# A change to a kernel

A Trainium2 kernel in raw Bass. Each change is traced through the code before it is run; then its result is given, and at the end why.

## The inputs

From the reference program:

~~~python
D_MODEL = 1024
BATCH = 1
SEQ = 256
DEPTH = 2
FOX_HEADS = 8
FOX_HEAD_DIM = 64
MLA_HEADS = 8
MLA_Q_RANK = 256
MLA_KV_RANK = 128
MLA_NOPE_DIM = 64
MLA_ROPE_DIM = 32
MLA_V_DIM = 64
ROPE_THETA = 10000.0
DN_HEADS = 8
DN_HEAD_DIM = 64
DN_CONV_WIDTH = 4
DN_CHUNK = 64
D_FF = 2816
Q_BLOCK = 128
N_BRANCH = 3
NORM_EPS = 1e-6
FOX_WIDTH = FOX_HEADS * FOX_HEAD_DIM
MLA_QK_DIM = MLA_NOPE_DIM + MLA_ROPE_DIM
MLA_WIDTH = MLA_HEADS * MLA_V_DIM
DN_WIDTH = DN_HEADS * DN_HEAD_DIM
IN_WIDTHS = (FOX_WIDTH, FOX_WIDTH, FOX_WIDTH, FOX_HEADS,
             MLA_Q_RANK, MLA_KV_RANK, MLA_ROPE_DIM,
             DN_WIDTH, DN_WIDTH, DN_WIDTH, DN_WIDTH, DN_HEADS, DN_HEADS,
             N_BRANCH * D_MODEL)
N_IN = sum(IN_WIDTHS)
CTX_LEN = 256
GRID_W = 64
HEAD_DIM = 64
AXIS_DIM = HEAD_DIM // 2
ATTN_WIDTH = D_MODEL // 2
N_Q_HEADS = ATTN_WIDTH // HEAD_DIM
N_KV_HEADS = N_Q_HEADS // 4
KV_WIDTH = N_KV_HEADS * HEAD_DIM
FOURIER_WIDTH = D_MODEL // 4
FOURIER_GROUP = 64
def setup_inputs(seed=0):
    out = dict(first_inputs(seed))
    for name, value in second_inputs(seed + 1).items():
        if name != "x":
            out[name + "_2"] = value
    return out
def setup_inputs(seed=0):
    import zlib
    import numpy as np
    out = dict(_drawn_inputs(seed))
    spreads = {}
    factors = {'mla_q_norm': 3.885,
     'ctx_2': 3.888,
     'norm1_g_2': 8.0,
     'norm2_g_2': 4.58,
     'q_norm_g_2': 8.0,
     'k_norm_g_2': 8.0,
     'gmlp_v_g_2': 8.0,
     'b_spatial_2': 8.0}
    for name, (base, spread) in spreads.items():
        noise = np.random.default_rng([zlib.crc32(name.encode()), seed]).standard_normal(out[name].shape)
        drawn = base * np.exp(spread * noise) if base else spread * noise
        out[name] = jnp.asarray(drawn.astype(out[name].dtype))
    for name, factor in factors.items():
        out[name] = (out[name] * factor).astype(out[name].dtype)
    return out
~~~

## The kernel

This version passes the check below. Parts that the changes do not touch are left out, as marked.

~~~python
from contextlib import ExitStack
import numpy as np
import concourse.bass as bass
from concourse import mybir
F32 = mybir.dt.float32
BF16 = mybir.dt.bfloat16
I32 = mybir.dt.int32
ALU = mybir.AluOpType
ACT = mybir.ActivationFunctionType
AX_X = mybir.AxisListType.X
EXP_LN = "natural_log_exp_and_others"
P = 128
T = 256
# ... lines 14 to 76 left out
MUS = {"one": 2 * FFN_MU, "ctx": TWO_MU, "twoa": TWO_MU, "two": TWO_MU}
# ... lines 78 to 85 left out
    out, seen, at = {}, {}, 0
# ... lines 87 to 101 left out
def one_order():
# ... lines 103 to 106 left out
    def dz(quarter):
        return [("part", ("dz", 0, 1, quarter, quarter + 1))]
# ... lines 109 to 162 left out
    at, out, uses = 0, {}, [0, 0, 0]
# ... lines 164 to 195 left out
    def __init__(self, handle, counts, first=0):
        counts.setdefault("twoa", counts.get("two", 0))
        self.handle, self.counts, self.start, at = handle, counts, {}, first
# ... lines 199 to 201 left out
    def at(self, c, k):
        return self.handle, self.counts.get(c.sec, 0) * c.turn + (self.start[c.sec] + k)
# ... lines 204 to 206 left out
def build(nc, stream, x_in, ctx_in, cond, positions, vec1, vec2, bada, consts, tables, out):
    with ExitStack() as ctx:
        def sb(name, shape, dt=F32):
            return ctx.enter_context(nc.sbuf_tensor(name, shape, dt))
        def sem(name):
            return ctx.enter_context(nc.semaphore(name))
# ... lines 213 to 301 left out
        spot = ctx.enter_context(nc.psum_tensor("spots", [P, 6, 512], F32))
# ... lines 303 to 306 left out
        w_bank, v_bank = spot[:, 4, 0:T], spot[:, 5, 0:T]
# ... lines 308 to 315 left out
        p1_done, p2_done, p4_done, p5_done, p6_done, p7_done = (signal(f"product{i}_done", **MUS) for i in (1, 2, 4, 5, 6, 7))
        p3_done = signal("product3_done", SLOTS, **MUS)
        sums_made = signal("weight_sums_made", **{k: 4 * n for k, n in MUS.items()})
        c1_kept, u2_kept, u4_kept = (signal(f"{n}_kept", **MUS) for n in ("c1", "u2", "u4"))
        c11_made, c21_made = (signal(f"{n}_made", 1, **MUS) for n in ("c11", "c21"))
        c22_made = signal("c22_made", **MUS)
        x_taken = signal("chain_bank_taken", 2, **MUS)
        x_diffs = signal("input_differences_made", one=8, ctx=4, two=4)
# ... lines 324 to 428 left out
        def by_tokens(c, k):
            return c.sec == "one" and k < FFN_UP
# ... lines 431 to 444 left out
        def _(sp):
# ... lines 446 to 448 left out
            for signal_ in (*lin_taken, *spot_taken, spot_ready, c11_made, c21_made):
                sp.sem_inc(signal_.handle, 1)
            base = 0
            for sec, (turns, groups) in SECTIONS.items():
                keys_at, size = STREAM["kv"]
                keys_at = base + keys_at["kuv", 0]
                base += size if sec == "twoa" else 0
# ... lines 456 to 512 left out
                if turns == 1:
                    for n in range(len(groups)):
                        load(n, base, before(Place(sec), n))
                        if (sec, n) == ("twoa", 1):
                            load_keys()
                else:
                    for l in range(turns):
                        for n in range(len(groups)):
                            load(n, l * size + base, before(Place(sec, l), n))
                            if (sec, l, n) == ("one", 0, 1):
                                load_small()
                base += turns * size
# ... lines 525 to 582 left out
        def _(pe):
# ... lines 584 to 617 left out
                else:
                    pe.wait_ge(*res_sums.at(c, i + 1))
                if context or added_up(c, i):
                    late = ()
                elif i == 0 and c.sec != "one" and c.sec != "cload":
                    late = (4, 5, 6, 7)
                else:
                    late = (6, 7, 4, 5)
                if c.sec == "one" or i != 1:
                    mm = pe.matmul(banks[:, 0, 0:T], ones[:, :], ctx_part if context else part[:, :], start=True, stop=not late,
                                   skip_group_check=True)
                for n, kt in enumerate(late):
                    if c.sec == "load":
                        pe.wait_ge(*res_squares.at(c, 2))
                    elif c.sec == "cload":
                        pe.wait_ge(*res_squares.at(Place("one", DEPTH - 1), 9 + n // 2))
                    elif late[0] == 4:
                        pe.wait_ge(*res_squares.at(c, square_base(c, i) + 3 + n // 2))
                    else:
                        pe.wait_ge(*res_squares.at(c, square_base(c, i) + 2 + n // 2))
                    mm = pe.matmul(banks[:, 0, 0:T], ones[:, :], sq[:, kt, :], start=False, stop=(n == len(late) - 1),
                                   skip_group_check=True)
                mm.then_inc(spot_ready.handle, 1)
            def ada_sums(c, i):
                banks = free_spot(c, ("ada", i))
                pe.wait_ge(cond_made, 1)
                pe.wait_ge(*ada_loaded.at(c, 16 * (i + 1)))
                for kt in range(KD):
                    for q in range(4):
                        w = vqv[:, kt * 512:kt * 512 + 512].rearrange("p (m c) -> p m c", m=4)[:, :, 32 * q:32 * q + 32]
                        mm = pe.matmul(banks[32 * q:32 * q + 32, 0, 0:P], cond_s[:, kt, :], w, start=(kt == 0),
                                       stop=(kt == KD - 1))
                mm.then_inc(spot_ready.handle, 1)
            def multiply(c, which):
                count, up = MUS[c.sec] // len(MU_GROUP[c.sec]), mu_up(c)
                base = count * which
                norms = 2 * KD * which if c.sec == "one" else KD
                before = (which or c.sec != "one")
                pe.wait_ge(*lin_taken[0].at(c, halves[c.sec] if before else 0))
                if not (c.sec == "one" and which):
                    pe.wait_ge(*lin_taken[1].at(c, halves[c.sec] if before else 0))
                pe.wait_ge(*spot_taken[2].at(c, SPOT_USES[c.sec][2] if before else 0))
                def quarter(dst, weights, n, moving, first, rows_=False):
                    if rows_:
                        for kt in range(n):
                            mm = pe.matmul(dst.rearrange("p (m c) -> p m c", m=2), moving(kt), weights[:, :, kt, :], start=(first and kt == 0),
                                           stop=(kt == n - 1), skip_group_check=True)
                        return mm
                    for m in range(2):
                        for kt in range(n):
                            mm = pe.matmul(dst[:, m * P:m * P + P], weights[:, m, kt, :], moving(kt),
                                           start=(first and m == 0 and kt == 0), stop=(kt == n - 1), skip_group_check=True)
                    return mm
                def normed_tile(k, kt, tile):
                    if k == 0:
                        whole = kt >= 4 and c.sec == "one" and c.turn and not which
                        pe.wait_ge(*normed.at(c, norms + (KD if whole else kt + 1)))
                    return tile
                def raw(k):
                    n_group = MU_GROUP[c.sec][which] + k
                    opening = (c.sec, c.turn, n_group) == ("one", 0, 0)
                    if opening:
                        pe.wait_ge(piece_here[0], 16)
                    else:
                        pe.wait_ge(*loaded[n_group % SLOTS].at(c, loads_before(SECTIONS[c.sec][1], n_group) * 16))
                    (a11, a12, _, _), n = mu_quarters(c, which, k), mu_half(c, k)
                    moving = mu_moving(c, which, k)
                    if k >= up:
                        units = DOWN_HALF if c.sec == "one" else (2,) * 4
                        chunk = (k - up) % len(units)
                        pe.wait_ge(*hidden_made.at(c, up * which + sum(units[:chunk + 1])))
                    pe.wait_ge(*x_taken.at(c, base + k - 1))
                    if k == 1 and c.sec == "one" and which:
                        pe.wait_ge(*lin_taken[1].at(c, halves[c.sec]))
                    quarter(mu_bank(c, which, k), a11, n, lambda kt: normed_tile(k, kt, moving(kt)[0][:, 0:P]), True, by_tokens(c, k)
                            ).then_inc(p1_done.handle, 1)
                    if opening:
                        pe.wait_ge(piece_here[1], 16)
                    pe.wait_ge(*c11_made.at(c, base + k))
                    quarter(w_bank, a12, n, lambda kt: normed_tile(k, 4 + kt, moving(kt)[1][:, 0:P]), True, by_tokens(c, k)
# ... lines 698 to 718 stand in the diff
                def end(k):
# ... lines 720 to 725 stand in the diff
                    pe.wait_ge(*sums_made.at(c, 4 * (base + k) + 4))
                    quarter(mu_bank(c, which, k), a12, n, lambda kt: moving(kt)[1][:, P:T], False, by_tokens(c, k)
                            ).then_inc(p3_done.handle, 1)
                raw(0)
                for k in range(count):
                    middle(k)
                    if c.sec == "one" and k in ada_units(c, which):
                        ada_sums(c, ADAS * which + ada_units(c, which).index(k))
                    if (c.sec, k) == ("ctx", FINAL_SUM):
                        square_sums(c, 2)
                    if k + 1 < count:
                        raw(k + 1)
                    elif c.sec in ("ctx", "twoa"):
                        sum_begun(c)
                    end(k)
                if c.sec == "twoa" or (which and last_layer(c)):
                    pe.wait_ge(*c21_made.at(c, base + count))
                    square_sums(c, 2 if c.sec == "one" else 1)
                    if c.sec == "one":
                        square_sums(Place("cload"), 0)
            def plain(c, name, i, part):
                u, _ = unit(c, name, i, part)
                w = group(c, "uqkv" if name in UQKV else name, i)
                w = w[:, {"uk": 2048, "uv": 2560}.get(name, 0):]
                dst = free_unit(c, u)
                if name == "lat":
                    pe.wait_ge(*x_taken.at(c, FFN_MU - 1 + part))
                    for m in range(2):
                        for n, kt in enumerate((0, 1, 2, 3, 6, 7, 4, 5)):
                            if (part, m) == (0, 0):
                                pe.wait_ge(*normed.at(c, KD + n + 1))
                            col = kt * 512 + (2 * part + m) * P
                            mm = pe.matmul(dst[:, m * T:m * T + T], w[:, col:col + P], mix_in[:, kt, :], start=(n == 0),
                                           stop=(n == KD - 1))
                        if (part, m) == (0, 1):
                            pe.wait_ge(*c21_made.at(c, FFN_MU))
                            square_sums(c, 0)
                elif name == "fv":
                    for kt in range(KD):
                        mm = pe.matmul(dst, act[:, kt, part * P:part * P + P], w[:, kt * 512:kt * 512 + 512],
                                       start=(kt == 0), stop=(kt == KD - 1))
                elif name == "uv":
                    mm = pe.matmul(dst, latn[:, 2, part * P:part * P + P], w[:, 0:512], start=True, stop=True)
                else:
                    k, width, rhs = {"uq": (2, 1024, latn), "uk": (1, 512, latn[:, 2:3, :])}.get(name, (KD, 512, act))
                    if name == "uq" and part == 0:
                        pe.wait_ge(*lat_made.at(c, 1))
                    for m in range(2):
                        mm = product(dst[:, m * T:m * T + T], w, k, width, (2 * part + m) * P, rhs,
                                     (mix_normed, c, 0) if (name, part, m) == ("fq", 0, 0) else None)
                mm.then_inc(lin_ready.handle, 1)
            def dense_part(c, name, i, part, first, end):
                u, bank = unit(c, name, i, part)
                w = group(c, name, i)
                dst = lin[:, bank, :] if first else free_unit(c, u)
                for quarter in range(first, end):
                    m, k0 = quarter // 2, 4 * (quarter % 2)
                    for kt in range(k0, k0 + 4):
                        col = kt * 512 + (2 * part + m) * P
                        mm = pe.matmul(dst[:, m * T:m * T + T], w[:, col:col + P], act[:, kt, :], start=(kt == 0),
                                       stop=(kt == KD - 1), skip_group_check=True)
                if end == 4:
                    mm.then_inc(lin_ready.handle, 1)
            def latnorm(c):
                banks = free_spot(c, ("latnorm", 0))
                pe.wait_ge(*squares.at(c, 1))
                pe.matmul(banks[:, 0, 0:T], ones[:, :], sq[:, 0, :], start=True, stop=False)
                pe.matmul(banks[:, 0, 0:T], ones[:, :], sq[:, 1, :], start=False, stop=True)
                pe.matmul(banks[:, 0, T:2 * T], ones[:, :], sq[:, 2, :], start=True, stop=True
                          ).then_inc(spot_ready.handle, 1)
            def rows(c):
                banks = free_spot(c, ("rowcols", 0))
                pe.wait_ge(*rows_done.at(c, 1))
                for t in range(TT):
                    tok = slice(t * P, t * P + P)
                    pe.matmul(banks[:, 0, t * 48:t * 48 + 16], row[ROWA:ROWA + ROWS, 4, tok],
                              cst[ROWA:ROWA + ROWS, ROWA:ROWA + ROWS], start=True, stop=True)
                    pe.matmul(banks[:, 0, t * 48 + 16:t * 48 + 32], row[ROWA:ROWA + ROWS, 5, tok],
                              cst[ROWA:ROWA + ROWS, ROWA:ROWA + ROWS], start=True, stop=True)
                for t in range(TT):
# ... lines 806 to 1219 left out
            def two(c, order):
                for step, i in order:
# ... lines 1222 to 1228 left out
                    elif step == "csum":
                        pe.wait_ge(*c21_made.at(Place("ctx"), TWO_MU))
# ... lines 1231 to 1251 left out
        def _(act_e):
# ... lines 1253 to 1278 left out
            def keep_raw(c, which, base, k):
                e_.wait_ge(*p1_done.at(c, base + k + 1))
# ... lines 1281 to 1292 left out
            def multiply(c, which):
                count, up = MUS[c.sec] // len(MU_GROUP[c.sec]), mu_up(c)
                base = count * which
                downs = len(DOWN_HALF) if c.sec == "one" else 4
                def keep_c1(k):
                    keep_raw(c, which, base, k)
# ... lines 1299 to 1322 left out
                for k in range(count):
                    e_.wait_ge(*p6_done.at(c, base + k + 1))
# ... lines 1325 to 1327 left out
                    if by_tokens(c, k):
# ... lines 1329 to 1332 left out
                        e_.wait_ge(*c11_made.at(c, base + k + 1))
                        gate_half(k, 0, c11)
                    e_.wait_ge(*p5_done.at(c, base + k + 1))
# ... lines 1336 to 1364 left out
                    if k < up:
                        if c.sec == "one":
                            e_.wait_ge(*p3_done.at(c, base + k + 1))
                            gate_half(k, 1, mu_bank(c, which, k))
                        else:
                            e_.wait_ge(*p3_done.at(c, base + k + 1))
# ... lines 1371 to 1374 left out
                    if k == up + downs and c.sec != "two":
                        e_.wait_ge(*x_taken.at(c, base + up + downs))
# ... lines 1377 to 1383 left out
                e_.wait_ge(*x_taken.at(c, base + count))
# ... lines 1385 to 1648 left out
        def _(ve):
# ... lines 1650 to 1676 left out
                ve.tensor_tensor(sq[:, 0:2, :], sq[:, 0:2, :], sq[:, 2:4, :], ALU.add)
                ve.drain()
                ve.tensor_tensor(part[:, :], sq[:, 0, :], sq[:, 1, :], ALU.add).then_inc(res_sums.handle, 1)
            def ada_bias(c, i):
                banks, free = wait_spot(c, ("ada", i))
                ve.wait_ge(bias_here, 16)
                m = bass.ds(c.turn * (4 * ADA_TURN) + 4 * i, 4)
                ve.transpose(ada_s[:, i % 2, 0:P], banks[:, 0, 0:P]).then_inc(free, 1)
                ve.drain()
                turned = ada_s[:, i % 2, 0:P].rearrange("p (m j) -> p m j", m=4)[:, :, 0:2]
                ve.tensor_tensor(mod[:, m, :], turned, bias_a[:, m].unsqueeze(2).to_broadcast([P, 4, 2]), ALU.add)
            def scale_of(tok, tiles):
                r = rstd[:, tok]
                return r.unsqueeze(1).to_broadcast([P, tiles, tok.stop - tok.start])
            def halves_of(tile):
                return tile.rearrange("p (m t) -> p m t", m=2)
            def angles():
                ve.wait_ge(consts_here, 16)
                ve.wait_ge(pos_here, 16)
                ve.tensor_copy(angle[:, 3, :], angle[:, 2, :].bitcast(I32))
                ve.drain()
                ve.tensor_scalar(angle[:, 3, :], angle[:, 3, :], cst[:, C_FREQ:C_FREQ + 1], None, ALU.mult)
                ve.drain()
                ve.tensor_scalar(angle[:, 4, :], angle[:, 3, :], 1 / TURN, None, ALU.mult)
                ve.drain()
                ve.tensor_scalar(angle[:, 4, :], angle[:, 4, :], ROUND, None, ALU.add)
                ve.drain()
                ve.tensor_scalar(angle[:, 4, :], angle[:, 4, :], ROUND, None, ALU.subtract)
                ve.drain()
            def folded_angles():
                for piece in TURN_PARTS:
                    ve.scalar_tensor_tensor(angle[:, 3, :], angle[:, 4, :], -piece, angle[:, 3, :], ALU.mult, ALU.add)
                    ve.drain()
                ve.tensor_scalar(angle[:, 0, :], angle[:, 3, :], HALF_TURN, -HALF_TURN, ALU.min, ALU.max)
                ve.drain()
                ve.scalar_tensor_tensor(angle[:, 1, :], angle[:, 0, :], -1.0, angle[:, 0, :], ALU.mult, ALU.max)
                ve.drain()
                ve.tensor_scalar(angle[:, 1, :], angle[:, 1, :], -1.0, QUARTER_TURN, ALU.mult, ALU.add).then_inc(turn_here, 1)
            def copy_constants():
                ve.tensor_copy(identb[:, :], ident)
                ve.tensor_copy(causal[:, :], cst[:, C_CAUSAL:C_CAUSAL + P])
                ve.tensor_copy(delta_mask[:, :], cst[:, C_DELTA:C_DELTA + P])
                for n in range(len(LEVELS)):
                    wide = C_LEVEL + n * P
                    ve.tensor_tensor(cst[:, C_LEVEL + n * CHUNK:C_LEVEL + (n + 1) * CHUNK], cst[:, wide:wide + CHUNK],
                                     cst[:, wide + CHUNK:wide + P], ALU.add)
                    ve.drain()
                ve.tensor_tensor(stacked, ident[:, 0:CHUNK], ident[:, CHUNK:P], ALU.add)
                ve.drain().then_inc(consts_made, 1)
            def early_sums(c, which, k):
                n_group = MU_GROUP[c.sec][which] + k
                a11, _, a21, a22 = mu_quarters(c, which, k)
                ve.wait_ge(*loaded[n_group % SLOTS].at(c, loads_before(SECTIONS[c.sec][1], n_group) * 16))
                ve.tensor_tensor(mu_sum(c, k), a21, a22, ALU.add).then_inc(sums_made.handle, 1)
                ve.tensor_tensor(a21, a11, a21, ALU.subtract).then_inc(sums_made.handle, 1)
            def multiply(c, which):
                count, up = MUS[c.sec] // len(MU_GROUP[c.sec]), mu_up(c)
                base = count * which
                downs = len(DOWN_HALF) if c.sec == "one" else 4
                first = c.sec == "one"
                next_layer = Place("one", c.turn + 1) if first and which and not last_layer(c) else None
                res = residual(c)[0]
                def sum_two(k):
                    a11 = mu_quarters(c, which, k)[0]
                    ve.drain()
                    ve.wait_ge(*p1_done.at(c, base + k + 1))
                    ve.tensor_tensor(a11, mu_sum(c, k), a11, ALU.subtract).then_inc(sums_made.handle, 1)
                def sum_four(k):
                    a11, a12, _, _ = mu_quarters(c, which, k)
                    ve.drain()
                    ve.wait_ge(*p2_done.at(c, base + k + 1))
                    ve.tensor_tensor(a12, a12, a11, ALU.subtract).then_inc(sums_made.handle, 1)
                def add_to(tiles, tok, src, m0):
                    if first:
                        return ve.scalar_tensor_tensor(res[:, m0:m0 + tiles, tok], src, 0.5, res[:, m0:m0 + tiles, tok],
                                                       ALU.mult, ALU.add)
                    for m in range(tiles):
                        ins = ve.scalar_tensor_tensor(res[:, m0 + m, tok], src[:, m, :], cur_of[c.sec][:, 40 + m0 + m:41 + m0 + m],
                                                      res[:, m0 + m, tok], ALU.mult, ALU.add)
                    return ins
# ... lines 1757 to 1762 stand in the diff
                    ve.wait_ge(*vec_here.at(c, 16))
                    ve.wait_ge(x_here[0], 16)
                    gained(act, V_FFN1, range(4))
                    ve.wait_ge(x_here[1], 16)
                    gained(act, V_FFN1, range(4, KD))
                    add_four(Place("load"), 0)
                    ve.drain()
                    first_difference()
                    ve.drain()
                    second_difference()
                    for piece in piece_here:
                        ve.wait_ge(piece, 16)
                    early_sums(c, 0, 0)
                elif first:
                    second_difference()
                else:
                    norm_two(c, 1, range(7))
                    ve.wait_ge(*normed.at(c, KD + 4))
                    first_difference()
                    norm_two(c, 1, range(7, KD))
# ... lines 1783 to 1789 stand in the diff
                        ve.wait_ge(*late_sums.at(before, i + 1))
                    else:
                        wait_spot(before, ("sum", i))
                ve.tensor_tensor(t4, high[:, :, tok0], t2, ALU.subtract).then_inc(x_diffs.handle, 1)
                sum_four(0)
                h1, h2, h4 = h_diff["one" if first else "two"]
                def differences(k):
                    ve.wait_ge(*h_moved.at(c, up * which + k + 1))
                    a, b = hT[:, 2 * k, :], hT[:, 2 * k + 1, :]
                    ve.tensor_tensor(h1[:, k, :], a[:, tok1], a[:, tok0], ALU.subtract)
                    ve.tensor_tensor(a[:, tok1], b[:, tok1], a[:, tok1], ALU.subtract)
                    ve.drain()
                    ve.tensor_tensor(h2[:, k, :], b[:, tok1], h1[:, k, :], ALU.subtract)
                    ve.drain()
                    ve.tensor_tensor(h4[:, k, :], b[:, tok0], h2[:, k, :], ALU.subtract).then_inc(hidden_made.handle, 1)
                def token_factors():
                    ve.wait_ge(*res_rstd.at(c, 2 * which))
                    ve.wait_ge(consts_here, 16)
                    ve.tensor_tensor(diagonal, rstd[:, :].rearrange("p (t c) -> p t c", t=TT),
                                     ident.unsqueeze(1).to_broadcast([P, TT, P]), ALU.mult)
                    ve.drain()
                    ve.tensor_reduce(token_rstd, diagonal, AX_X, ALU.add).then_inc(token_rstds.handle, 1)
                for k in range(count):
                    x_bank = mu_bank(c, which, k)
                    m0 = 4 * ((k - up) // downs)
                    ve.wait_ge(*p2_done.at(c, base + k + 1))
                    ve.wait_ge(*c1_kept.at(c, base + k + 1))
                    ve.tensor_tensor(c11, w_bank, c1s[k % 2], ALU.add).then_inc(c11_made.handle, 1)
                    if k == 0 and first:
                        token_factors()
                    if k >= up:
                        ve.drain()
                        add_to(2, tok0, halves_of(c11), m0)
                    if k + 1 < count:
                        early_sums(c, which, k + 1)
                    ve.wait_ge(*u4_kept.at(c, base + k + 1))
                    ve.wait_ge(*p7_done.at(c, base + k + 1))
                    ve.tensor_tensor(c2[:, :, tok1], halves_of(v_bank), halves_of(u4s[k % 2]), ALU.add
                                     ).then_inc(c22_made.handle, 1)
                    if k + 1 < count:
                        sum_two(k + 1)
                    elif next_layer:
                        early_sums(next_layer, 0, 0)
                    if first and 1 <= k <= up:
                        differences(k - 1)
                    ve.wait_ge(*u2_kept.at(c, base + k + 1))
                    ve.wait_ge(*p4_done.at(c, base + k + 1))
                    ve.tensor_tensor(c2[:, :, tok0], halves_of(v_bank), halves_of(u2s[k % 2]), ALU.add
                                     ).then_inc(c21_made.handle, 1)
                    if k + 1 < count:
                        sum_four(k + 1)
                    if k >= up:
                        ve.drain()
                        ins = add_to(2, slice(0, T), c2, m0 + 2)
                        if k == count - 1:
                            ins.then_inc(low_made.handle, 1)
                            if first and which == 0:
                                ve.drain()
                                gained(mix_in, V_MIX, (6, 7))
                            elif next_layer:
                                ve.drain()
                                gained(act, V_FFN1, (6, 7))
                        ve.wait_ge(*p3_done.at(c, base + k + 1))
                        add_to(2, tok1, halves_of(x_bank), m0).then_inc(x_taken.handle, 1)
                        if k == up + downs and c.sec != "two":
                            add_four(c, (2 * which) if first else 1)
                            if first and which == 0:
                                gained(mix_in, V_MIX, range(4))
                            elif next_layer:
                                ve.wait_ge(*vec_here.at(next_layer, 16))
                                gained(act, V_FFN1, range(4))
                                ve.drain()
                                first_difference()
                        if k == count - 1 and first and which == 0:
                            ve.drain()
                            gained(mix_in, V_MIX, (4, 5))
                        elif k == count - 1 and next_layer:
                            ve.drain()
                            gained(act, V_FFN1, (4, 5))
                    elif first:
# ... lines 1870 to 1880 left out
                    else:
# ... lines 1882 to 1888 left out
                        ve.tensor_tensor(h1[:, d, :], a[:, :, tok1], a[:, :, tok0], ALU.subtract).then_inc(x_taken.handle, 1)
                        ve.tensor_tensor(a[:, :, tok1], b[:, :, tok1], a[:, :, tok1], ALU.subtract)
                        ve.drain()
                        ve.tensor_tensor(h2[:, d, :], b[:, :, tok1], h1[:, d, :], ALU.subtract)
                        ve.drain()
                        ve.tensor_tensor(h4[:, d, :], b[:, :, tok0], h2[:, d, :], ALU.subtract).then_inc(hidden_made.handle, 1)
# ... lines 1895 to 1942 left out
            def rows(c):
# ... lines 1944 to 1959 left out
                ve.tensor_tensor(row[a, 3, :].rearrange("p (c i) -> p c i", c=CHUNKS), chunks,
                                 chunks[:, :, CHUNK - 1:CHUNK].to_broadcast([ROWS, CHUNKS, CHUNK]), ALU.subtract)
# ... lines 1962 to 2064 left out
            def first_inverse(c):
                level_mask(0)
                ve.drain()
                ve.tensor_tensor(all_mats(inv_t), stacked.unsqueeze(1).to_broadcast([P, 16, CHUNK]), all_mats(b_m),
                                 ALU.subtract).then_inc(level_made.handle, 1)
# ... lines 2070 to 2075 left out
            def level(c, s):
                def less(i, dst):
                    banks, free = wait_spot(c, ("level", s), i)
                    flat = dst.rearrange("p t e q c -> p t (e q c)")
                    ve.tensor_tensor(flat, flat, banks, ALU.subtract).then_inc(free, 1)
# ... lines 2081 to 2087 left out
            def scan_v(c, k):
                banks, free = wait_spot(c, ("scan_v", k))
                half = slice(HD * (k % 2), HD * (k % 2) + HD)
                ve.tensor_tensor(vnew[half, :], kbe[half, k // 2, :], banks[half, 0, :], ALU.subtract).then_inc(free, 1)
# ... lines 2092 to 2127 left out
            def first_difference():
                low = act[:, 0:4, :]
                return ve.tensor_tensor(x_diff[0], low[:, :, P:T], low[:, :, 0:P], ALU.subtract).then_inc(x_diffs.handle, 1)
# ... lines 2131 to 2340 left out
    for at, name in ((V_FFN1, "ffn1_norm"), (V_MIX, "mix_norm"), (V_FFN2, "ffn2_norm"), (V_BGATE, "b_gate"),
                     (V_QN, "mla_q_norm"), (V_KVN, "mla_kv_norm")):
# ... lines 2343 to 2366 left out
    for at in (0, 16, 64, 80):
# ... lines 2368 to 2385 left out
    at = np.stack([n // 64, n % 64]).astype(np.float32)
# ... lines 2387 to 2432 left out
~~~

## The check

Each version is built for the chip and then run in the instruction-level simulator with its race detector on. The run must end, and the outputs must be finite and agree with the reference within bounds. A version can fail by a data race, a semaphore race, a deadlock, NaN or inf, wrong values, a read of memory that it has not written, or a refusal by the build. The simulator fills memory that was never written with NaN and refuses most reads of bytes that still belong to an earlier tile.

## Change 1, to the kernel above

~~~diff
--- before.py
+++ after.py
@@ -698,21 +698,26 @@
                             ).then_inc(p2_done.handle, 1)
                     if opening:
                         square_sums(*input_sum(c, which))
+                def seventh(k, a21, n, moving):
+                    if k == 0:
+                        pe.wait_ge(*x_diffs.at(c, 4 * which + 2))
+                        pe.wait_ge(*sums_made.at(c, 4 * (base + k) + 2))
+                    pe.wait_ge(*c21_made.at(c, base + k))
+                    quarter(v_bank, a21, n, lambda kt: moving(kt)[0][:, P:T], True, by_tokens(c, k)).then_inc(p7_done.handle, 1)
                 def middle(k):
                     (a11, _, a21, _), n = mu_quarters(c, which, k), mu_half(c, k)
                     moving, (t1, t2, _) = mu_moving(c, which, k), mu_diffs(c, k)
                     if k == 0:
-                        pe.wait_ge(*x_diffs.at(c, 4 * which + 2))
+                        seventh(k, a21, n, moving)
+                        pe.wait_ge(*x_diffs.at(c, 4 * which + 3))
                     pe.wait_ge(*c1_kept.at(c, base + k + 1))
                     pe.wait_ge(*sums_made.at(c, 4 * (base + k) + 3))
                     quarter(mu_bank(c, which, k), a11, n, lambda kt: t2[:, moving(kt)[2], :], False, by_tokens(c, k)
                             ).then_inc(p6_done.handle, 1)
                     if k == 0 and c.sec == "one" and (c.turn or which):
                         square_sums(*input_sum(c, which))
-                    if k == 0:
-                        pe.wait_ge(*x_diffs.at(c, 4 * which + 4))
-                    pe.wait_ge(*c21_made.at(c, base + k))
-                    quarter(v_bank, a21, n, lambda kt: moving(kt)[0][:, P:T], True, by_tokens(c, k)).then_inc(p7_done.handle, 1)
+                    if k:
+                        seventh(k, a21, n, moving)
                     pe.wait_ge(*u2_kept.at(c, base + k + 1))
                     quarter(mu_bank(c, which, k), mu_sum(c, k), n, lambda kt: t1[:, moving(kt)[2], :], False,
                             by_tokens(c, k)).then_inc(p5_done.handle, 1)
@@ -720,6 +725,8 @@
                     (_, a12, _, a22), n = mu_quarters(c, which, k), mu_half(c, k)
                     moving, (_, _, t4) = mu_moving(c, which, k), mu_diffs(c, k)
                     pe.wait_ge(*c22_made.at(c, base + k + 1))
+                    if k == 0:
+                        pe.wait_ge(*x_diffs.at(c, 4 * which + 4))
                     quarter(v_bank, a22, n, lambda kt: t4[:, moving(kt)[2], :], False, by_tokens(c, k)
                             ).then_inc(p4_done.handle, 1)
                     pe.wait_ge(*u4_kept.at(c, base + k + 1))
@@ -1757,6 +1764,7 @@
                 t1, t2, t4 = x_diff
                 low, high, tok0, tok1 = act[:, 0:4, :], act[:, 4:8, :], slice(0, P), slice(P, T)
                 def second_difference():
+                    ve.tensor_tensor(low[:, :, tok1], high[:, :, tok1], low[:, :, tok1], ALU.subtract).then_inc(x_diffs.handle, 1)
                     ve.tensor_tensor(t2, high[:, :, tok1], t1, ALU.subtract).then_inc(x_diffs.handle, 1)
                 ve.drain()
                 if first and which == 0 and c.turn == 0:
@@ -1783,7 +1791,6 @@
                     ve.wait_ge(*normed.at(c, 2 * KD))
                     second_difference()
                 sum_two(0)
-                ve.tensor_tensor(low[:, :, tok1], high[:, :, tok1], low[:, :, tok1], ALU.subtract).then_inc(x_diffs.handle, 1)
                 if first and which == 0:
                     before, i = input_sum(c, which)
                     if added_up(before, i):
~~~

### Trace

1. The diff, in order.
 - PE gains `seventh(k, a21, n, moving)`: waits on `x_diffs`, `sums_made` and `c21_made`, then product 7 into `v_bank` (spot bank 5).
 - `middle(0)` runs product 7 before product 6. The `x_diffs` value before product 6 goes from +2 to +3, and the +4 wait leaves the product 7 position.
 - For `k > 0`, product 7 keeps its place.
 - `end(0)` gains the `x_diffs` +4 wait before product 4.
 - VectorE: the in-place `low[:, :, tok1]` subtraction moves from after `sum_two(0)` to the front of `second_difference`.

2. Count of `x_diffs` for `which = 0`. The increments were t1 = 1, t2 = 2, low = 3, t4 = 4. They are now t1 = 1, low = 2, t2 = 3, t4 = 4. Product 7 reads `moving(kt)[0][:, P:T]`, the changed low half, after 2. Product 6 reads `t2` after 3, and product 4 reads `t4` after 4. For `which = 1`, `4 * which` gives 6, 7 and 8, matching `one=8`. Every increment printed comes from VectorE, whose queue is strict FIFO by the Trainium skill's PSUM page. The counts agree.

3. Does the earlier overwrite spoil `t1` or `t2`? `first_difference` reads `low[:, :, P:T]` and counts 1 before `second_difference` starts. In the opening, `ve.drain()` stands between them; in `elif first`, the drain ahead of the branch does; in the other branch, `norm_two` and `ve.wait_ge(*normed.at(c, 2 * KD))` do. `t2` is `high[:, :, tok1] - t1` and never reads low. The overwrite reads only high and its own old elements, and `t2` already needed the same high operand. Its operands are therefore present, and the two adjacent instructions share only an input.

4. The subtraction used to follow `sum_two(0)`, so it also inherited `p1_done`. Is a PE reader of original low tok1 now exposed? Product 1 uses `moving(kt)[0][:, 0:P]` and product 2 uses `moving(kt)[1][:, 0:P]`, both token half 0. The printed square sums read `part`, `ctx_part` or `sq`. Product 3 reads `[1][:, P:T]`, the high half, which stays unmodified. Product 7 is the only printed reader of low tok1 in the multiplication, and it wants the new value. This closes on the slices, with the body of `mu_moving` left out.

5. `t4` reads `t2`. Between them stands `sum_two(0)`, whose first instruction is `ve.drain()`. The ADD-engine read-after-write that the skill's VectorE page warns about is covered.

6. Weights for product 7 at `k = 0`: `early_sums` increments first for `mu_sum`, then for `a21 = a11 - a21`. The wait `4 * (base + k) + 2` is met at the second. The third is `sum_two`, changing `a11`, which product 7 does not use. Product 6 still waits for +3. For a middle or last `k`, product 7 follows that +3 wait, hence also +2. Its `x_diffs` need was met at `k = 0`, and later hidden operands have `hidden_made` in `raw`.

7. Is `v_bank` free when product 7 starts earlier? `pe.wait_ge(*c21_made.at(c, base + k))` moved with it. For base 0 the initial `sp.sem_inc` supplies the extra 1; for later uses the wait covers VectorE's last read of `v_bank`. The multiply entry also waits for `spot_taken[2]`. ScalarE may be keeping c1 from `mu_bank` and VectorE may be reading `w_bank`, spot 4; `v_bank` is spot 5. Product 7's start clears written bits only in its own bank, so product 1's partial sum survives for product 6. Product 4 then accumulates into `v_bank` after `c22_made`.

8. Can the new order deadlock? Product 7 at `k = 0` needs low, a21 and the old c21. `sum_two(0)` needs product 1, already issued. Product 6 needs t2, made before `sum_two`. VectorE may then wait through `late_sums` or `wait_spot(before, ("sum", i))` for square sums. PE issues these after product 6, and GpSimd raises `late_sums`, both without needing t4. It asks for +4 only in `end(0)`. No cycle appears.

9. Does anything use `p7_done` as proof of product 6 or of the square sums? The printed waiter is VectorE, and it first waits on `u4_kept`. It then waits on `u2_kept` for the other half. `sum_two(1)` has its own `p1_done`. Product 3 remains last on PE for each unit, so `p3_done` is not weakened.

10. Does `raw(1)`, now ahead of the +4 wait, need t4? It reads token half 0 and waits on `c11_made` at `base + 1`, which VectorE increments after issuing t4. Product 5 uses t1 and `mu_sum`. Product 4 also has `c22_made` in front of it. Nothing reads t4 early.

11. Correction to step 5: the engine meant there is VectorE; its drain conclusion stands.

12. No fault follows from the printed lines. The riskiest new access is product 7's early read of the in-place low half, closed by `pe.wait_ge(*x_diffs.at(c, 4 * which + 2))`. Residual doubt lies with omitted readers of `act`. The forecast is that the check passes.

Verdict before the run: it passes the check (chance of passing: 91 in 100).

### Result

The version passed the check. It also gave the right result on a Trainium2 chip.

## Why change 1 passed

A near version failed with a data race:

~~~text
RaceCondition: Single-core race (core 0)
READ(weights0) without proper synchronization with prior op WRITE(weights0) that updates first_weight_piece2_here to 16, but this READ only waited on first_weight_piece2_here >= 0. The prior op is SDMA packets on HWDGE queue of SP (qSPDynamicHW) engines 0,1,2,3,4,5,6,7,8,9,10,11,12,13,14,15 (#4 on engine 0).
Prior Instruction I-67 :  SP DMACopy out=[dt.float32@weights0_set+256:[[4096, 128], [512, 4], [1, 256]]] in=[dt.float32@stream_set+256:[[4096, 128], [512, 4], [1, 256]]] queue=qSPDynamicHW mode=Copy oob_is_err=True cce_op=AluOpType.bypass single_packet=False ant_dge_precooked=True  update:S[first_weight_piece2_here]+=16
[cut]
~~~

From that version to this one:

~~~diff
--- before.py
+++ after.py
@@ -702,4 +702,5 @@
                     if k == 0:
                         pe.wait_ge(*x_diffs.at(c, 4 * which + 2))
+                        pe.wait_ge(*sums_made.at(c, 4 * (base + k) + 2))
                     pe.wait_ge(*c21_made.at(c, base + k))
                     quarter(v_bank, a21, n, lambda kt: moving(kt)[0][:, P:T], True, by_tokens(c, k)).then_inc(p7_done.handle, 1)
~~~

The weak place is product 7 at `k == 0`. It now runs before product 6, so the wait `sums_made` at `4 * (base + k) + 3` no longer stands in front of its read of `a21`.

The line that keeps it right is `pe.wait_ge(*sums_made.at(c, 4 * (base + k) + 2))`. The second increment comes from `ve.tensor_tensor(a21, a11, a21, ALU.subtract)` in `early_sums`. In the opening, VectorE reaches that only after `for piece in piece_here: ve.wait_ge(piece, 16)`. One wait therefore covers both the landed load and the rewritten operand. PE's own printed piece waits are on `piece_here[0]` and `piece_here[1]`.

The near version lacks exactly this line. Its message reports a READ of `weights0` that waited on `first_weight_piece2_here >= 0`, against the DMA that raises it to 16. The message as printed does not name the reader. The one line that differs stands in front of product 7 at `k == 0`. Products 1 and 2 are issued before it, and product 6 has its own +3 wait, so the reader is product 7's read of `a21`. In the kernel before the change, the +3 wait preceded product 7 and gave the same cover.

The moved subtraction holds too: products 7, 6 and 4 wait for 2, 3 and 4 of `x_diffs`, in VectorE's issue order of low, t2 and t4.

The deciding rule comes from the code and the message: a read of DMA-written bytes must be ordered after the DMA's completion, here by a wait chain from the DMA's completion semaphore.

The trace in hindsight. Step 6 decided it: it checked that +2 is met at the `a21` subtraction. It did not follow the chain back to the DMA pieces, which is what the near version's message reports. Step 12 named the `x_diffs` wait as guarding the riskiest access instead.

Step 4, "the only printed reader of low tok1 in the multiplication", is false taken literally: VectorE's `first_difference` reads `low[:, :, P:T]`, as step 3 itself says. Among PE products it holds. Step 5's "ADD-engine" should be VectorE, as step 11 corrects. Step 8's "PE issues these after product 6" does not hold for the opening, where `if opening: square_sums(*input_sum(c, which))` stands after product 2 in `raw(0)`. Those sums need no t4 either, so its conclusion stands.

Steps 4, 8 and 9 rest partly on left-out lines: `mu_moving`, the sum waits and ScalarE's part. The passing run and the right chip result settle the doubt about omitted `act` readers for this case.

To carry over. When a matmul is moved ahead of a neighbour's wait, list what that wait gave it transitively, including the DMA load behind a weight-sum count. Check that a remaining or new wait covers both the load and the in-place rewrite.
